# A change to a kernel

A Trainium2 kernel in raw Bass. Each change is traced through the code before it is run; then its result is given, and at the end why.

## The inputs

From the reference program:

~~~python
D_MODEL = 1024
BATCH = 1
SEQ = 256
DEPTH = 1
DEC_BATCH = 8
DEC_SEQ = 1
PAST_LEN = 1024
PAGE_SIZE = 128
HEAD_DIM = 64
NSA_HEADS = 8
NSA_GROUPS = 2
NSA_HPG = NSA_HEADS // NSA_GROUPS
CMP_BLK = 32
CMP_STRIDE = 16
SEL_BLK = 64
N_SEL = 16
WINDOW = 512
MOBA_HEADS = 8
MOBA_BLK = 256
MOBA_TOPK = 3
N_BUCKETS = 32
MAX_DISTANCE = 1024
PEER_HEADS = 8
PEER_N_KEYS = 128
PEER_HALF = 128
PEER_TOPK = 16
N_EXPERTS = PEER_N_KEYS * PEER_N_KEYS
NSA_QB = 64
MOBA_QB = 16
PEER_BLK = 256
DN_ALPHA = (2 * DEPTH) ** 0.25
DN_BETA = (8 * DEPTH) ** -0.25
LN_EPS = 1e-5
NEG = -1e30
SPLIT_SIZES = (NSA_HEADS * HEAD_DIM, 4 * NSA_GROUPS * HEAD_DIM, 2 * NSA_GROUPS * HEAD_DIM,
               3 * NSA_HEADS, MOBA_HEADS * HEAD_DIM, 2 * MOBA_HEADS * HEAD_DIM, 2 * D_MODEL)
N_IN = sum(SPLIT_SIZES)
kernel_name = 'hybrid_nsa_moba_peer_step'
_drawn_inputs = setup_inputs
def setup_inputs(seed: int = 0) -> dict:
    key = jax.random.key(seed)
    ks = jax.random.split(key, 24)
    f32 = jnp.float32
    n_pages = PAST_LEN // PAGE_SIZE
    n_pool = (DEC_BATCH * n_pages * 5) // 4
    win_len = min(WINDOW, PAST_LEN)
    def nrm(k, shape, scale):
        return jax.random.normal(k, shape, f32) * scale
    page_table = jax.random.permutation(ks[5], n_pool)[:DEC_BATCH * n_pages].reshape(DEC_BATCH, n_pages).astype(jnp.int32)
    return {
        'x_prompt': nrm(ks[0], (BATCH, SEQ, D_MODEL), 1.0),
        'x_sample': nrm(ks[1], (DEC_BATCH, DEC_SEQ, D_MODEL), 1.0),
        'cache_nsa': nrm(ks[2], (DEPTH, n_pool, PAGE_SIZE, 4, NSA_GROUPS, HEAD_DIM), 1.0),
        'cache_moba': nrm(ks[3], (DEPTH, n_pool, PAGE_SIZE, 2, MOBA_HEADS, HEAD_DIM), 1.0),
        'state_nsa_win': nrm(ks[4], (DEPTH, DEC_BATCH, win_len, 2, NSA_GROUPS, HEAD_DIM), 1.0),
        'page_table': page_table,
        'w_in': nrm(ks[6], (DEPTH, D_MODEL, N_IN), D_MODEL ** -0.5),
        'nsa_cmp_pe': nrm(ks[7], (DEPTH, 2, CMP_BLK, HEAD_DIM), 0.02),
        'nsa_cmp_w': nrm(ks[8], (DEPTH, 2, CMP_BLK, HEAD_DIM, HEAD_DIM), (CMP_BLK * HEAD_DIM) ** -0.5),
        'w_branch_a': nrm(ks[9], (DEPTH, NSA_HEADS * HEAD_DIM, D_MODEL), (NSA_HEADS * HEAD_DIM) ** -0.5),
        'w_branch_b': nrm(ks[10], (DEPTH, MOBA_HEADS * HEAD_DIM, D_MODEL), (MOBA_HEADS * HEAD_DIM) ** -0.5),
        'w_out': nrm(ks[11], (DEPTH, D_MODEL, D_MODEL), DN_BETA * D_MODEL ** -0.5),
        'ln1_g': 1.0 + nrm(ks[12], (DEPTH, D_MODEL), 0.02),
        'ln1_b': nrm(ks[13], (DEPTH, D_MODEL), 0.02),
        'peer_wq': nrm(ks[14], (DEPTH, D_MODEL, PEER_HEADS * 2 * PEER_HALF), D_MODEL ** -0.5),
        'peer_keys': nrm(ks[15], (DEPTH, PEER_HEADS, 2, PEER_N_KEYS, PEER_HALF), PEER_HALF ** -0.5),
        'peer_u': nrm(ks[16], (DEPTH, N_EXPERTS, D_MODEL), D_MODEL ** -0.5),
        'peer_v': nrm(ks[17], (DEPTH, N_EXPERTS, D_MODEL), DN_BETA),
        'ln2_g': 1.0 + nrm(ks[18], (DEPTH, D_MODEL), 0.02),
        'ln2_b': nrm(ks[19], (DEPTH, D_MODEL), 0.02),
        'rel_bias': nrm(ks[20], (N_BUCKETS, NSA_HEADS + MOBA_HEADS), 0.5),
    }
def setup_inputs(seed=0):
    import zlib
    import numpy as np
    out = dict(_drawn_inputs(seed))
    spreads = {}
    factors = {'nsa_cmp_pe': 3.829, 'ln2_g': 2.91, 'ln2_b': 2.842}
    for name, (base, spread) in spreads.items():
        noise = np.random.default_rng([zlib.crc32(name.encode()), seed]).standard_normal(out[name].shape)
        drawn = base * np.exp(spread * noise) if base else spread * noise
        out[name] = jnp.asarray(drawn.astype(out[name].dtype))
    for name, factor in factors.items():
        out[name] = (out[name] * factor).astype(out[name].dtype)
    return out
~~~

## The kernel

This version passes the check below. Parts that the changes do not touch are left out, as marked.

~~~python
import math
from contextlib import ExitStack
import concourse.bass as bass
from concourse import mybir
F32 = mybir.dt.float32
U32 = mybir.dt.uint32
I32 = mybir.dt.int32
ALU = mybir.AluOpType
ACT = mybir.ActivationFunctionType
AXX = mybir.AxisListType.X
P = 128
D = 1024
KD = D // P
TP = 256
NB = 8
T = TP + NB
HD = 64
# ... lines 18 to 22 left out
NCMP_D = PAST // 16 - 1
# ... lines 24 to 35 left out
W_MRG = W_CONV + 2
W_BRANCH = W_MRG + 16
W_OUT = W_BRANCH + 8
W_Q = W_OUT + 8
NW = W_Q + 16
RING = 8
PGRING = 3
PGW = 640
STRIP = 32
STRIPS = P // STRIP
UNROLL = 2
GROUPS = 8
HEAD_T = 2
SLOTS = 8
# ... lines 50 to 58 stand in the diff
C_HM = C_MASKC + 2
C_GSUM = C_HM + 8
C_SELB = C_GSUM + ROWS
C_IDX = C_SELB + 8
C_DIAG = C_IDX + 16
# ... lines 64 to 74 left out
def ring_slots():
    slots, before, loads, last, count = [], [], [], {}, {}
    for n in range(NW):
# ... lines 78 to 82 left out
        slot = n % RING if n < W_MRG else (n - W_MRG) % PGRING if n < W_BRANCH else (n - W_BRANCH + PGRING) % RING
# ... lines 84 to 87 left out
        last[slot] = n
# ... lines 89 to 91 left out
W_SLOT, W_BEFORE, W_LOADS = ring_slots()
# ... lines 93 to 105 left out
    def loose(self, ins):
        self.off += 1
        ins.then_inc(self.sem, 1)
    def settle(self):
        self.eng.wait_ge(self.sem, self.base + self.off)
    def enter(self, i, per, first=0):
        self.start, self.per = self.base + self.off, per
# ... lines 113 to 116 left out
def hybrid_layer(nc, a):
    ctx = ExitStack()
    with ctx:
# ... lines 120 to 124 left out
        x_n = sb("x_n", [P, 3, D])
# ... lines 126 to 128 left out
        ring = sb("ring", [P, RING, D])
        big = sb("big", [P, 16384])
        pg_r = sb("pg_r", [P, NPG * PGW])
        ps = ctx.enter_context(nc.psum_tensor("ps", [P, 8, 512], F32))
# ... lines 133 to 137 left out
        ident = cst[:, C_ID:C_ID + P]
        feat = feat_r[:, :].rearrange("p (n t) -> p n t", t=T)
        xT = xT_r[:, :].rearrange("p (k t) -> p k t", t=T)
# ... lines 141 to 145 left out
        xT2_flat = feat_r[:, T_KC * T:(T_KC + KD) * T]
        xT2 = xT2_flat.rearrange("p (k t) -> p k t", t=T)
        o_n = big[:, 0:2048].rearrange("p (t h d) -> p t h d", t=2, h=16)
        qz = big[:, 2048:3072].rearrange("p (m r t) -> p m r t", m=2, r=2)
        s_p = big[:, 3072:4608].rearrange("p (r c) -> p r c", r=2)
        pT = big[:, 4608:5376]
# ... lines 152 to 158 stand in the diff
        pw = big[0:ROWS, 2050:2563]
        pc = big[0:ROWS, 2563:2626]
        pTm = big[:, 2626:3138].rearrange("p (g r) -> p g r", r=ROWS)
        pTs = big[:, 3138:3650].rearrange("p (g r) -> p g r", r=ROWS)
        pTw = big[:, 3650:3906].rearrange("p (g r) -> p g r", r=ROWS)
        pTc = big[0:NCMP_D, 3906:3970]
# ... lines 165 to 167 left out
        oT = feat_r[:, 0:KD * T].rearrange("p (k t) -> p k t", t=T)
        kc_dk = sb("kc_dk", [P, NB * NCMP_D])
# ... lines 170 to 177 left out
        stats1 = sb("stats1", [P, 3, 12])
        mean_var = sb("mean_var", [P, 3, 2])
        dev1 = sb("dev1", [P, 2, 3])
        lnT = sb("lnT", [P, 2, KD])
# ... lines 182 to 187 left out
        qbd_a = qa_r[:, :].rearrange("p (b r) -> p b r", b=NB)
        ez = sb("ez", [P, 2 * ROWS + P])
        gz = sb("gz", [24, ROWS])
        pnz = sb("pnz", [NB, 4, 4 * NB])
        scores = feat_r[:, 0:4096]
# ... lines 193 to 202 stand in the diff
        oneh = kv_flat[:, 3088:3344]
        val = kv_flat[:, 3344:3376].rearrange("p (c k) -> p c k", c=2)
        idu = kv_flat[:, 3376:3408].bitcast(U32).rearrange("p (c k) -> p c k", c=2)
        idf = kv_flat[:, 3408:3440].rearrange("p (c k) -> p c k", c=2)
        fpos = kv_flat[:, 3440:3456].bitcast(U32)
        fi = kv_flat[:, 3456:3472].bitcast(U32)
# ... lines 209 to 233 left out
        w_used = sem("w_used")
# ... lines 235 to 252 left out
        od_mm, od_sb, oc_mm, or_sb, od_T, oTd_sb = (
            sem(n) for n in ("od_mm", "od_sb", "oc_mm", "or_sb", "od_T", "oTd_sb"))
        m_sb, mix_sb, ln_in, h_sb, hT_mm, hT_sb = (
            sem(n) for n in ("m_sb", "mix_sb", "ln_in", "h_sb", "hT_mm", "hT_sb"))
        keys_in, q_sb, sc_mm, sc_sb = (sem(n) for n in ("keys_in", "q_sb", "sc_mm", "sc_sb"))
# ... lines 258 to 260 left out
        uv_in = [sem(f"uv_in{i}") for i in range(SLOTS)]
# ... lines 262 to 264 left out
        nrm_sb, csh_sb = sem("nrm_sb"), sem("csh_sb")
        var_sb, std_sb = sem("var_sb"), sem("std_sb")
        mgate_sb, mixt_mm, mixt_sb, kev_sb = (sem(n) for n in ("mgate_sb", "mixt_mm", "mixt_sb", "kev_sb"))
# ... lines 268 to 272 left out
        brt_mm, m0_sb, out0_mm = (sem(n) for n in ("brt_mm", "m0_sb", "out0_mm"))
        q0_mm, q0_sb, sc0_mm, sc0_sb = (sem(n) for n in ("q0_mm", "q0_sb", "sc0_mm", "sc0_sb"))
        wo_in, lnT_in = [sem("wo_in0"), sem("wo_in1")], sem("lnT_in")
        out_w, out_kv, out_y = sem("out_w"), sem("out_kv"), sem("out_y")
        dve_own, pool_own, act_own = sem("dve_own"), sem("pool_own"), sem("act_own")
# ... lines 278 to 284 left out
        def load_values(eng, places, b):
            if b == 0:
                for half in range(2):
                    eng.wait_ge(kv_used[half], NB)
# ... lines 289 to 298 left out
        def _(sp):
            sp.dma_start(xT_r[:, :], a["xT"]).then_inc(xT_in, 16)
            def weight(n):
                if W_BEFORE[n] is not None:
                    sp.wait_ge(w_used, W_BEFORE[n] + 1)
                sp.dma_start(ring[:, W_SLOT[n], :], a["wall"][n]).then_inc(w_in[W_SLOT[n]], 16)
# ... lines 305 to 308 left out
            with sp.Fori(1, turns) as it:
                for j in range(RING):
                    sp.wait_ge(w_used, it * RING + (j + 1 - RING))
# ... lines 312 to 316 left out
            sp.wait_ge(w_used, W_CONV)
# ... lines 318 to 324 left out
            for half in range(2):
                if half == 0:
                    load_chunk(0, 0, 0, 0, None)
                    sp.dma_start(a["win_sample"][:, 0:511, :], a["win_state"][:, 1:512, :]).then_inc(out_w, 16)
                    sp.wait_ge(w_used, W_MRG)
# ... lines 330 to 336 left out
            sp.dma_start(xT2_flat, a["xT"]).then_inc(xT_in, 16)
# ... lines 338 to 345 left out
                        weight(W_MRG + i + PGRING)
            def load_out(c):
                sp.dma_start(w_out[c], a["wall"][W_OUT + 4 * c:W_OUT + 4 * c + 4].rearrange("n p k -> p n k")).then_inc(wo_in[c], 16)
            sp.wait_ge(od_mm, NB - 1)
# ... lines 350 to 358 stand in the diff
            sp.dma_start(lnT[:, :, :], a["ln1_T"]).then_inc(lnT_in, 16)
            for c in range(2):
                sp.dma_start(keysT[c], a["keysT"][:, 8 * c:8 * c + 8, :]).then_inc(keys_in, 16)
            for n in range(W_Q, W_Q + 2):
                weight(n)
            for i, nm in enumerate(("ln1_g", "ln1_b", "ln2_g", "ln2_b")):
                sp.dma_start(ln_rows[:, i, :], a[nm].broadcast_to([P, D])).then_inc(ln_in, 16)
# ... lines 366 to 368 left out
            sp.dma_start(h_scr, x_n[0:NB, 2, :]).then_inc(hs_out, 16)
            sp.wait_ge(hs_out, 16)
            sp.dma_start(h_rep, h_scr.unsqueeze(1).broadcast_to([NB, TOPK, D])).then_inc(hrep_in, 16)
            sp.wait_ge(sc_sb, 32)
# ... lines 373 to 385 left out
            sp.dma_start(a["y_prompt"][0:P, :], x_n[:, 0, :]).then_inc(out_y, 16)
            sp.wait_ge(y_sb, 2)
            sp.dma_start(a["y_prompt"][P:TP, :], x_n[:, 1, :]).then_inc(out_y, 16)
            sp.wait_ge(y_sb, 3)
            sp.dma_start(a["y_sample"], x_n[0:NB, 2, :]).then_inc(out_y, 16)
            sp.wait_ge(out_y, 48)
            sp.wait_ge(out_w, 16)
            sp.wait_ge(out_kv, 16 * 9)
        @block.gpsimd
        def _(pool):
# ... lines 396 to 402 left out
            pool.wait_ge(w_used, W_MRG)
# ... lines 404 to 408 left out
            def stage_q(j, first):
                for m, tile in ((0, T_QA), (1, T_QB)):
                    done = (qza_sb, qzb_sb)[m]
                    if not first:
                        pool.wait_ge(qk_mm, j * 4 + (m - 1))
                    for r in range(2):
                        pool.tensor_copy(qz[r * HD:(r + 1) * HD, m:m + 1, r, :],
                                         feat[r * HD:(r + 1) * HD, bass.ds(j + tile, 1), 0:TP]).then_inc(done, 1)
# ... lines 417 to 437 left out
            def fetch_turn(turn, half, idx_ap):
                zero = isinstance(turn, int) and turn == 0
                pool.tensor_copy(idx_r[:, half, :], idx_ap).then_inc(idx_st, 1)
                pool.wait_ge(idx_st, turn + 1)
                pool.sem_inc(idx_go, 1)
                for g in range(TURN_G):
                    if not zero:
                        pool.wait_ge(v_used, turn * SLOTS + (UNROLL * (g + 1) - SLOTS))
# ... lines 446 to 453 stand in the diff
                pool.wait_ge(e_sb, found(tt, h))
                pool.sem_inc(idx_go, 1)
                for i in range(HEAD_T):
                    fetch_turn(h * HEAD_T + (TURN0[tt] + i), i, eidx[:, tt, bass.ds(h * TOPK + i * SLOTS, SLOTS)])
# ... lines 458 to 464 left out
        def _(act):
            act.sem_inc(proj_sb, 2)
            act.wait_ge(pt_in, 16)
            with act.Fori(0, T_MRG // 2) as i:
                for j in range(2):
                    load_segment(act, i * 2 + (NB * NPG - 2 * (T_MRG // 2) + j), cta_in)
                    act.wait_ge(w_used, i * 2 + (j + 1))
                    nc.scalar.copy(feat[:, bass.ds(i * 2 + j, 1), :], ps[:, j:j + 1, 0:T]).then_inc(proj_sb, 1)
            act.wait_ge(w_used, T_MRG)
            nc.scalar.copy(feat[:, T_GATE, :], ps[:, 0, 0:T]).then_inc(proj_sb, 1)
# ... lines 475 to 481 left out
            for g in range(1, 12, 2):
# ... lines 483 to 487 left out
                nc.scalar.copy(dst, src if g < 8 else src[0:NB]).then_inc(kvt_a, 1)
            act.wait_ge(kvt_a, 6)
            act.wait_ge(kvt_v, 6)
            for tt in range(2):
                r = slice(tt * P, (tt + 1) * P)
                for nm, lo, hi in (("nsa_prompt", 0, 4), ("win_prompt", 4, 6), ("moba_prompt", 6, 14)):
                    act.dma_start(a[nm][r, :].rearrange("p (n c) -> p n c", c=P), kv_n[:, tt, lo:hi, :]).then_inc(out_kv, 16)
            act.dma_start(a["nsa_sample"].rearrange("p (n c) -> p n c", c=P), smp_n[:, 0:4, :]).then_inc(out_kv, 16)
            act.dma_start(a["moba_sample"].rearrange("p (n c) -> p n c", c=P), smp_n[:, 6:14, :]).then_inc(out_kv, 16)
            act.dma_start(a["win_sample"][:, 511, :].rearrange("p (n c) -> p n c", c=P), smp_n[:, 4:6, :]).then_inc(out_kv, 16)
            own = Chain(act, act_own)
            for c in range(2):
                act.wait_ge(w_used, W_CONV + c + 1)
                for g in range(2):
                    src, dst = slice((1 - g) * HD, (2 - g) * HD), slice(g * HD, (g + 1) * HD)
                    lo = 1 - g
                    nc.scalar.copy(other_p[dst, c, :], ps[src, 1 + c, 18 * g + lo:18 * g + lo + 17]).then_inc(csh_sb, 1)
# ... lines 505 to 519 left out
            def turn(u, s):
# ... lines 521 to 523 left out
                nc.scalar.copy(pT[0:rows, 0:n], ps[0:rows, 2, 0:n]).then_inc(pt_a, 1)
# ... lines 525 to 533 left out
            def merge_copy(i):
                n = W_MRG + i
                act.wait_ge(w_used, n + 1)
                if i < MRG_AHEAD:
                    nc.scalar.copy(feat[:, T_MRG + i, :], ps[:, MRG_BANK[i], 0:T]).then_inc(proj_sb, 1)
                else:
                    nc.scalar.activation(feat[:, T_MRG + i, :], ps[:, MRG_BANK[i], 0:T], ACT.Sigmoid).then_inc(proj_sb, 1)
            done = 0
# ... lines 542 to 555 left out
            def deviation(n):
                tt = n
                r = P if tt < 2 else NB
                act.wait_ge(var_sb, n + 3)
                nc.scalar.sqrt(stats[0:r, 15:16], stats[0:r, 14:15]).then_inc(std_sb, 1)
# ... lines 561 to 568 stand in the diff
            act.wait_ge(lnT_in, 16)
            features(0)
            def first_features(n):
                act.wait_ge(q0_mm, n + 1)
                if n >= 2:
                    act.wait_ge(sc0_mm, n - 1)
# ... lines 575 to 591 stand in the diff
                    act.wait_ge(sc_mm, n - 1)
                nc.scalar.copy(qT2[:, n % 2, P:T], ps[:, n % 2, P:T]).then_inc(q_sb, 1)
            def other_scores(n):
                act.wait_ge(sc_mm, n + 1)
                nc.scalar.copy(scores[:, 2048 + n * P:2048 + (n + 1) * P], ps[:, 2 + n % 2, P:2 * P]).then_inc(sc_sb, 1)
                nc.scalar.copy(scores_s[0:NB, n * P:(n + 1) * P], ps[0:NB, 2 + n % 2, 2 * P:3 * P]).then_inc(sc_sb, 1)
# ... lines 598 to 602 left out
            def weights(g, q, weight_of, sample=False):
                act.wait_ge(dot_sb, g * UNROLL + UNROLL)
                nc.scalar.activation(gel[:, q, :], dots[:, q, :], ACT.Gelu).then_inc(gel_sb, 1)
                if not (isinstance(g, int) and g < GROUPS):
                    act.wait_ge(v_used, g * UNROLL + (UNROLL - GROUPS * UNROLL))
# ... lines 608 to 614 left out
            def head_group(tt, h, q):
# ... lines 616 to 622 left out
                weights(h * GROUPS + (TURN_G * TURN0[tt] + q), q,
                        lambda s: gk[:, tt, bass.ds(h * TOPK + (q * UNROLL + s), 1)])
            def heads(tt, lo, hi):
                with act.Fori(lo, hi) as h:
                    own.enter(h, GROUPS * UNROLL, lo)
# ... lines 628 to 643 stand in the diff
                    other_features(OTHERS_AT[g - 1])
                if g - 2 in FIRST_AT:
# ... lines 646 to 656 stand in the diff
                head_group(0, 7, q)
            for q in range(GROUPS):
                head_group(1, 0, q)
            deviation(0)
            heads(1, 1, 7)
            for q in range(GROUPS):
# ... lines 663 to 669 left out
        def _(pe):
            mm, tp = nc.tensor.matmul, nc.tensor.transpose
            pe.wait_ge(xT_in, 16)
            def proj_body(it, tiles):
                for j in range(tiles):
# ... lines 675 to 678 left out
                    last.then_inc(w_used, 1)
# ... lines 680 to 704 left out
            for c in range(2):
                n = W_CONV + c
                pe.wait_ge(w_in[W_SLOT[n]], 16 * W_LOADS[n])
# ... lines 708 to 715 left out
                last.then_inc(w_used, 1)
# ... lines 717 to 727 left out
            def scores(u, j, s):
# ... lines 729 to 735 left out
                bank = 0
# ... lines 737 to 779 left out
            def decode_scores(c):
                half, b = divmod(c, NB)
# ... lines 782 to 791 left out
                at = b // 4 * STRIP
                mm(ps[at:at + STRIP, (6, 5)[half], :], qbd_a[:, b, at:at + STRIP], chunk[:, :, 512:640], start=b % 4 == 0, stop=b % 4 == 3,
                   tile_position=(0, at)).then_inc(kv_used[c % 2], 1)
# ... lines 795 to 819 left out
            mm(ps[0:ROWS, 4, 72:75], gz[:, :], cst[0:24, C_B24:C_B24 + 3], start=True, stop=True).then_inc(sd_mm, 1)
# ... lines 821 to 824 left out
            def merge_gate(i):
                n = W_MRG + i
                pe.wait_ge(w_in[W_SLOT[n]], 16 * W_LOADS[n])
# ... lines 828 to 833 left out
                last.then_inc(w_used, 1)
            pe.wait_ge(oT_v, 1)
            pe.wait_ge(imp_rd, 1)
            mm(ps[0:ROWS, 2, 0:NCMP_D], cst[0:ROWS, C_GSUM:C_GSUM + ROWS], pc, start=True, stop=True).then_inc(imp_mm, 1)
# ... lines 838 to 848 left out
            mm(ps[0:NB, 6, 328:344], cst[0:ROWS, C_SELB:C_SELB + 8], small[0:ROWS, 72:88], start=True, stop=True).then_inc(pnew_mm, 1)
            tp(ps[0:NCMP_D, 6, 256:320], pc, cst[0:ROWS, 0:ROWS]).then_inc(pdt_mm, 1)
# ... lines 851 to 854 left out
            def add_own(b):
                pe.wait_ge(od_sb, b + 1)
                mm(ps[0:4 * NB, 2, 0:P], cst[:, C_ZJ + 28 - 4 * b:C_ZJ + 60 - 4 * b], sel_n[:, b % 2, :], start=b == 0, stop=b == NB - 1)
                mm(ps[0:NB, 3, :], cst[:, C_ZE + 7 - b:C_ZE + 15 - b], sel_m[:, b % 2, :], start=b == 0, stop=b == NB - 1).then_inc(oc_mm, 1)
# ... lines 859 to 863 left out
            for b in range(NB):
# ... lines 865 to 886 left out
                mm(on, pTc[:, rb], vc_dn[:, b, :], start=False, stop=True).then_inc(od_mm, 1)
                if b:
                    add_own(b - 1)
                for i in MRG_BEHIND[b]:
                    merge_gate(i)
# ... lines 892 to 902 stand in the diff
            for n in range(8):
                w = W_BRANCH + n
# ... lines 905 to 911 stand in the diff
                last = tp(ps[:, 2, 288 + j * NB:288 + (j + 1) * NB], own_m[:, j * P:(j + 1) * P], ident[0:NB, 0:NB])
            last.then_inc(od_T, 1)
            pe.wait_ge(m0_sb, 8)
            for c in range(2):
                pe.wait_ge(wo_in[c], 16)
                for k in range(KD):
                    last = mm(ps[:, c, :], mT[:, k, first], w_out[c][:, :, k * P:(k + 1) * P], start=(k == 0), stop=(k == KD - 1))
                last.then_inc(out0_mm, 1)
            def rows_to_features(tt):
                r = P if tt < 2 else NB
                pe.wait_ge(nrm_sb, tt + 1)
# ... lines 923 to 929 stand in the diff
                for k in range(KD):
                    last = mm(ps[:, n % 2, cols], ring[:, W_SLOT[w], k * P:(k + 1) * P], xT[:, k, cols], start=(k == 0), stop=(k == KD - 1))
                last.then_inc(done, 1)
            def keys_of(n):
                return keysT[n // 8][:, n % 8, :]
            def first_query(n):
                w = W_Q + n
                pe.wait_ge(w_in[W_SLOT[w]], 16 * W_LOADS[w])
                if n >= 2:
                    pe.wait_ge(q0_sb, n - 1)
                features_times(n, first, q0_mm)
            def first_keys(n):
                pe.wait_ge(q0_sb, n + 1)
                if n >= 2:
# ... lines 944 to 968 stand in the diff
                if n >= 2:
# ... lines 970 to 976 stand in the diff
                    pe.wait_ge(mixt_sb, n - 1)
                for k in range(KD):
                    last = mm(ps[:, n % 2, others], w_out[n // 4][:, n % 4, k * P:(k + 1) * P], mT[:, k, others], start=(k == 0), stop=(k == KD - 1))
# ... lines 980 to 986 stand in the diff
                if n == 0:
                    pe.wait_ge(hT_sb, 3 * KD)
                if n >= 2:
                    pe.wait_ge(q_sb, n - 1)
                features_times(n, others, w_used)
            def other_keys(n):
                pe.wait_ge(q_sb, n + 1)
                if n >= 2:
                    pe.wait_ge(sc_sb, 2 * (n - 1))
# ... lines 996 to 1005 left out
            def add_rows(tt, h, q):
                for s in range(UNROLL):
                    slot = (q % TURN_G) * UNROLL + s
                    pe.wait_ge(diag_sb, h * TOPK + (SLOTS * TURN0[tt] + q * UNROLL + s + 1))
                    stop = isinstance(h, int) and s == UNROLL - 1 and (tt == 2 and q == TURN_G - 1 or h == 7 and q == GROUPS - 1)
                    for c in range(2):
                        row = uv_rows[:, slot, D + c * 512:D + (c + 1) * 512]
                        if tt < 2:
                            last = mm(ps[:, 4 + 2 * tt + c, :], diag[:, q, s, :], row, start=False, stop=stop)
                        else:
                            last = mm(ps[0:NB, c, :], diag[:, q, s, 0:NB], row, start=False, stop=stop)
                    last.then_inc(v_used, 1)
            pe.wait_ge(h_sb, 1)
# ... lines 1019 to 1035 stand in the diff
            pe.wait_ge(q0_sb, 16)
            pe.wait_ge(q_sb, 16)
            residual(2)
            for tt, lo in ((0, ITEM_HEADS), (1, 0)):
                with pe.Fori(lo, 7) as h:
                    for q in range(GROUPS):
# ... lines 1042 to 1047 left out
        def _(dve):
            own = Chain(dve, dve_own)
            v = nc.vector
            TT, TS, STT = v.tensor_tensor, v.tensor_scalar, v.scalar_tensor_tensor
# ... lines 1052 to 1079 left out
            for c in range(2):
                dve.wait_ge(csh_sb, 4 * (c + 1))
                half = [slice(g * HD, (g + 1) * HD) for g in range(2)]
# ... lines 1083 to 1085 left out
                for g in range(2):
                    dst = (kc_dk[:, :], vc_dT)[c].rearrange("p (b n) -> p b n", b=NB)
                    STT(dst[half[g]], ps[half[g], 4 + 2 * c + g, :].rearrange("p (b n) -> p b n", b=NB)[:, :, g:g + NCMP_D],
                        kc_p[half[g], c, 16:17], other[half[g], c, :, :], ALU.add, ALU.add).then_inc(comp_sb, 1)
# ... lines 1090 to 1098 left out
            def add_bias(u, j, s):
# ... lines 1100 to 1102 left out
                bank, b = 0, s % 2
# ... lines 1104 to 1123 left out
            def weigh(u, j, s):
# ... lines 1125 to 1148 left out
                else:
                    own(TT(o_part[:, :].rearrange("p (t r d) -> p t r d", t=2, r=2), src, wb, ALU.mult))
                    TT(out, out, o_part[:, :].rearrange("p (t r d) -> p t r d", t=2, r=2), ALU.add).then_inc(o_sb, 1)
            def key_half(half):
                dve.wait_ge(kv_used[1], 4 * (half + 1))
# ... lines 1154 to 1256 left out
            def own_columns(b):
                dve.wait_ge(od_mm, b + 1)
# ... lines 1259 to 1266 left out
            own.loose(v.tensor_copy(own_n, ps[0:4 * NB, 2, 0:P]))
            own.loose(v.tensor_copy(own_m, ps[0:NB, 3, :]))
            own.settle()
            v.engine_nop().then_inc(or_sb, 1)
            dve.wait_ge(mgate_sb, 1)
# ... lines 1272 to 1279 stand in the diff
                own(TT(mT[:, n, cols], mT[:, n, cols], mtmp[:, cols], ALU.add))
# ... lines 1281 to 1287 stand in the diff
            own.settle()
            v.engine_nop().then_inc(oTd_sb, 1)
# ... lines 1290 to 1296 stand in the diff
                half = slice(c * 512, (c + 1) * 512)
                dve.wait_ge(out0_mm, c + 1)
                own(STT(x_n[:, 0, half], x_n[:, 0, half], ALPHA, ps[:, c, :], ALU.mult, ALU.add))
                own.loose(v.bn_stats(stats1[:, 0, 6 * c:6 * c + 6], x_n[:, 0, half]))
            own.settle()
            own(v.bn_aggr(mean_var[:, 0, :], stats1[:, 0, :].rearrange("p (a b) -> p a b", a=2)))
            TS(dev1[:, 1, 0:1], mean_var[:, 0, 1:2], EPS, None, ALU.add).then_inc(var_sb, 1)
            gate_sum_others(0, 1)
# ... lines 1305 to 1311 stand in the diff
                    cols = slice(n * P, (n + 1) * P)
                    own.loose(STT(x_n[:, 1, cols], x_n[:, 1, cols], ALPHA, ps[:, 2 + n % 2, P:2 * P], ALU.mult, ALU.add))
# ... lines 1314 to 1336 stand in the diff
                own(TT(x_n[0:r, tt, :], x_n[0:r, tt, :], ln_rows[0:r, 1, :], ALU.add))
                dve.sem_inc(h_sb, 1)
            norms = [2]
            def layer_norm(tt, g, done, src=None):
# ... lines 1341 to 1347 left out
                TS(stats[0:r, 14:15], stats[0:r, 13:14], EPS, None, ALU.add).then_inc(var_sb, 1)
                dve.wait_ge(std_sb, norms[0] + 1)
# ... lines 1350 to 1353 left out
                TT(xr, xr, ln_rows[0:r, g + 1, :], ALU.add).then_inc(done, 1)
            def find(tt, h, part):
# ... lines 1356 to 1359 left out
                def largest(k):
# ... lines 1361 to 1364 left out
                    carry()
                    for i in halves:
                        own.loose(v.max_index(idu[0:r, i, k:k + 8], val[0:r, i, k:k + 8], rest[0:r, i, :]))
                    own.settle()
# ... lines 1369 to 1374 stand in the diff
                    carry()
                    for i in halves:
                        own.loose(v.match_replace(rest[0:r, i, :], val[0:r, i, 0:8], rest[0:r, i, :], -3.0e38))
                    own.settle()
                elif part == 1:
# ... lines 1380 to 1411 left out
            def normalise(tt, h, count):
                r, c = (P, 0) if tt < 2 else (ROWS_S, 1)
                dve.wait_ge(gexp_sb, count)
                own(v.reciprocal(gsum[0:r, c:c + 1], gsum[0:r, c:c + 1]))
                own(TS(gk[0:r, tt, bass.ds(h * TOPK, TOPK)], bexp[0:r, c, :], gsum[0:r, c:c + 1], None, ALU.mult))
                dve.sem_inc(nm_sb, 1)
            def dot(g, q, turn, hrow):
                if not (isinstance(g, int) and g < GROUPS):
                    dve.wait_ge(gel_sb, g + (1 - GROUPS))
                for s in range(UNROLL):
                    slot = (q % TURN_G) * UNROLL + s
                    dve.wait_ge(uv_in[slot], turn * 16 + 16)
                    v.tensor_tensor_reduce(out=uv_rows[:, slot, 0:D], in0=uv_rows[:, slot, 0:D], in1=hrow, scale=1.0, scalar=0.0,
                                           op0=ALU.mult, op1=ALU.add, accum_out=dots[:, q, s:s + 1]).then_inc(dot_sb, 1)
            def head(tt, h, before, after, scored={}):
                for q in range(GROUPS):
# ... lines 1428 to 1437 stand in the diff
                        if (h, q) == (2, 4):
                            layer_rows(2)
                    for job in before.get(q, ()):
                        find(*job)
                    dot(h * GROUPS + (TURN_G * TURN0[tt] + q), q, h * HEAD_T + (TURN0[tt] + q // TURN_G), x_n[:, tt, :])
                    for job in after.get(q, ()):
                        normalise(*job)
            def steady(tt, h):
                head(tt, h, {0: [(tt, h + 1, 2)], 1: [(tt, h + 1, 3)], 6: [(tt, h + 2, 0)], 7: [(tt, h + 2, 1)]},
                     {6: [(tt, h + 1, h + (NH + 3) if tt else h + 2)]}, {} if tt else {6: h * 2 + 6})
            def heads(tt, lo, hi, per):
                with dve.Fori(lo, hi) as h:
                    own.enter(h, per, lo)
                    steady(tt, h)
                own.leave(hi - lo)
# ... lines 1453 to 1475 stand in the diff
            head(0, 7, {0: [(1, 0, 2)], 1: [(1, 0, 3)], 2: [(2, 0, 0)], 3: [(2, 0, 1)], 4: [(2, 0, 2)], 5: [(2, 0, 3)],
                        6: [(1, 1, 0)], 7: [(1, 1, 1)]}, {6: [(1, 0, NH + 1)], 7: [(2, 0, FOUND_S)]})
            at = own.base + own.off
            steady(1, 0)
            per = own.base + own.off - at
# ... lines 1481 to 1530 left out
def kernel(**inputs):
# ... lines 1532 to 1537 left out
    cols = lambda lo, n: w[:, lo:lo + n]
# ... lines 1539 to 1548 left out
    branch = np.concatenate([wa, i["w_branch_b"][0]], axis=0)
    wall = np.concatenate([tiles(w_feat)[:T_MRG], conv.reshape(2, P, D), tiles(w_feat)[T_MRG:], tiles(branch), tiles(i["w_out"][0]), tiles(i["peer_wq"][0])], axis=0)
# ... lines 1551 to 1602 left out
~~~

## The check

Each version is built for the chip and then run in the instruction-level simulator with its race detector on. The run must end, and the outputs must be finite and agree with the reference within bounds. A version can fail by a data race, a semaphore race, a deadlock, NaN or inf, wrong values, a read of memory that it has not written, or a refusal by the build. The simulator fills memory that was never written with NaN and refuses most reads of bytes that still belong to an earlier tile. The race detector takes semaphore waits and drains, with what follows from them, as order. Queue order serves between TensorE's matmuls and transposes, except in the row-tile case below; on another engine it does not order a compute instruction's write after an earlier compute instruction's read, whatever the distance. It also counts as data races, when nothing orders them, two engines on one PSUM bank and 32-partition quadrant, reads included; two matmuls from different row tiles of one tiling mode into one bank and quadrant; and two Pool instructions in which different Q7 cores both read or both write the same 16 partitions, the cores being counted from each operand's start partition. A wait on an engine's compute instruction covers its earlier compute instructions. Most reads of SBUF or PSUM bytes last written under another tensor's name are refused, padding included.

## Change 1, to the kernel above

~~~diff
--- before.py
+++ after.py
@@ -50,9 +50,10 @@
 TURN_G = SLOTS // UNROLL
 TURN0 = (0, P // 8, P // 4)
 TURNS = P // 4 + 1
-FIRST_AT = {15: 8, 16: 9, 19: 10, 20: 11, 23: 12, 24: 13, 25: 14, 26: 15}
-OTHERS_AT = {11: 0, 12: 1, 13: 2, 14: 3, 17: 4, 18: 5, 21: 6, 22: 7, **{19 + n: n for n in range(8, 16)}}
-ITEM_HEADS = 5
+FIRST_AT = {1: 4, 2: 5, 8: 6, 10: 7, 19: 8, 20: 9, 22: 10, 25: 11, 28: 12, 30: 13, 33: 14, 36: 15}
+OTHERS_AT = {16: 0, 17: 1, 18: 2, 21: 3, 24: 4, 26: 5, 29: 6, 32: 7, 35: 8, 37: 9, 38: 10, 40: 11, 41: 12, 42: 13, 44: 14, 45: 15}
+ITEM_HEADS = 6
+BRANCH_BANK = (4, 6, 2, 4, 6, 2, 0, 4)
 C_ID = 0
 C_ONE = C_ID + P
 C_MASKC = C_ONE + P
@@ -152,7 +153,7 @@
         biasd = big[:, 5376:7426].rearrange("p (m k) -> p m k", m=2)
         win_v = big[:, 8192:12288].rearrange("p (b c d) -> p b c d", b=NB, c=4)
         win_k = big[:, 12288:16384].rearrange("p (b k) -> p b k", b=NB)
-        w_out = [big[:, at:at + 4 * D].rearrange("p (n k) -> p n k", n=4) for at in (12288, 8192)]
+        w_out = [big[:, at:at + 4 * D].rearrange("p (n k) -> p n k", n=4) for at in (8192, 12288)]
         pm = big[:, 0:1025]
         psl = big[0:ROWS, 1025:2050]
         half0 = pg_r[:, 4096:5120].rearrange("p (n k) -> p n k", k=512)
@@ -193,10 +194,11 @@
         scores_s = feat_r[:, 6144:8192]
         keysT = (feat_r[:, 16 * T:16 * T + D].rearrange("p (n k) -> p n k", n=8), pg_r[:, 4096:5120].rearrange("p (n k) -> p n k", n=8))
         h_rep = feat_r[:, 8192:9216]
+        early = xT[:, :, P:2 * P]
         kv_flat = kv_n[:, :, :, :].rearrange("p t n c -> p (t n c)")
         diag = kv_flat[:, 0:2048].rearrange("p (g s k) -> p g s k", g=GROUPS, s=UNROLL)
         mtmp = kv_flat[:, 1256:1256 + T]
-        mixT = kv_flat[:, 1520:1520 + 2 * T].rearrange("p (r t) -> p r t", r=2)
+        mixT = kc_dk[:, 0:2 * (T - P)].rearrange("p (r t) -> p r t", r=2)
         qT2 = kv_flat[:, 2048:2048 + 2 * T].rearrange("p (r t) -> p r t", r=2)
         rest = kv_flat[:, 2576:2832].rearrange("p (c k) -> p c k", c=2)
         cand = kv_flat[:, 2832:3088]
@@ -350,9 +352,9 @@
             for n in range(W_BRANCH, W_OUT):
                 weight(n)
             sp.wait_ge(win_mm, 1)
+            load_out(1)
+            sp.wait_ge(od_mm, NB)
             load_out(0)
-            sp.wait_ge(od_mm, NB)
-            load_out(1)
             sp.wait_ge(out_kv, 16 * 9)
             sp.dma_start(x_n[:, 0:2, :], a["x_prompt"].rearrange("(t p) d -> p t d", p=P)).then_inc(x_in, 16)
             sp.dma_start(x_n[0:NB, 2, :], a["x_sample"]).then_inc(x_in, 16)
@@ -446,8 +448,8 @@
                         pool.sem_inc(idx_go, 1)
                     for s in range(UNROLL):
                         slot = g * UNROLL + s
-                        if zero and slot == SLOTS // 2:
-                            pool.wait_ge(w_used, W_Q)
+                        if zero and slot in (4, 6):
+                            pool.wait_ge(w_used, W_OUT + 4 * (slot // 2 - 1))
                         off = bass.IndirectOffsetOnAxis(ap=idx_r[:, half, slot:slot + 1], axis=0)
                         pool.indirect_dma_start(uv_rows[:, slot, :], None, a["peer_uv"], off).then_inc(uv_in[slot], 16)
             def rows_of_head(tt, h):
@@ -561,8 +563,8 @@
             def features(tt):
                 act.wait_ge(hT_mm, tt + 1)
                 r = P if tt < 2 else NB
-                for k in range(KD):
-                    nc.scalar.activation(xT[:, k, tt * P:tt * P + r], ps[:, (2, 6, 0)[tt] + k // 4, (k % 4) * P:(k % 4) * P + r], ACT.Identity,
+                for k in range(KD if tt else KD // 2):
+                    nc.scalar.activation(xT[:, k, tt * P:tt * P + r], ps[:, (0, 6, 0)[tt] + k // 4, (k % 4) * P:(k % 4) * P + r], ACT.Identity,
                                          bias=lnT[:, 1, k:k + 1], scale=lnT[:, 0, k:k + 1]).then_inc(hT_sb, 1)
             act.wait_ge(var_sb, 1)
             nc.scalar.sqrt(dev1[:, 0, 0:1], dev1[:, 1, 0:1]).then_inc(std_sb, 1)
@@ -575,17 +577,8 @@
                 nc.scalar.copy(qT2[:, n % 2, 0:P], ps[:, n % 2, 0:P]).then_inc(q0_sb, 1)
             def first_scores(n):
                 act.wait_ge(sc0_mm, n + 1)
-                at = rest[:, n, :] if n < 2 else scores[:, n * P:(n + 1) * P]
+                at = rest[:, n, :] if n < 2 else early[:, n, :] if n < 8 else scores[:, n * P:(n + 1) * P]
                 nc.scalar.copy(at, ps[:, 2 + n % 2, 0:P]).then_inc(sc0_sb, 1)
-            first_features(0)
-            first_features(1)
-            first_scores(0)
-            first_scores(1)
-            first_features(2)
-            for n in range(3, 8):
-                first_features(n)
-                first_scores(n - 1)
-            first_scores(7)
             def other_features(n):
                 act.wait_ge(w_used, W_Q + n + 1)
                 if n >= 2:
@@ -628,16 +621,28 @@
                     for q in range(GROUPS):
                         head_group(tt, h, q)
                 own.leave(hi - lo)
+            first_features(0)
+            first_features(1)
+            first_scores(0)
+            first_scores(1)
+            first_features(2)
+            first_features(3)
             expert_exps(1, 0)
-            act.wait_ge(out_kv, 16 * 9)
-            for n in range(8):
+            first_scores(2)
+            first_scores(3)
+            def mix_features(n):
                 act.wait_ge(w_used, W_OUT + n + 1)
                 if n >= 2:
                     act.wait_ge(mixt_mm, n - 1)
-                nc.scalar.copy(mixT[:, n % 2, P:T], ps[:, n % 2, P:T]).then_inc(mixt_sb, 1)
-            act.wait_ge(mixt_mm, 8)
+                nc.scalar.copy(mixT[:, n % 2, :], ps[:, n % 2, P:T]).then_inc(mixt_sb, 1)
+            act.wait_ge(out_kv, 16 * 9)
+            for n in range(6):
+                mix_features(n)
             for g in range(ITEM_HEADS * GROUPS):
                 head_group(0, *divmod(g, GROUPS))
+                if g == 0:
+                    mix_features(6)
+                    mix_features(7)
                 if g - 1 in FIRST_AT:
                     first_features(FIRST_AT[g - 1])
                 if g - 1 in OTHERS_AT:
@@ -646,11 +651,12 @@
                     first_scores(FIRST_AT[g - 2])
                 if g - 2 in OTHERS_AT:
                     other_scores(OTHERS_AT[g - 2])
-                if g == GROUPS:
+                if g == GROUPS + 3:
                     act.wait_ge(var_sb, 2)
                     nc.scalar.sqrt(dev1[:, 0, 1:3], dev1[:, 1, 1:3]).then_inc(std_sb, 1)
-                if g == GROUPS + 2:
+                if g == GROUPS + 6:
                     features(1)
+                if g == GROUPS + 7:
                     features(2)
             heads(0, ITEM_HEADS, 7)
             for q in range(GROUPS):
@@ -892,11 +898,11 @@
             add_own(NB - 1)
             pe.wait_ge(od_sb, NB)
             pe.wait_ge(proj_sb, T_MRG + 2 + 16)
-            def branch(n, cols, done):
+            def branch(n, cols, bank, done):
                 w = W_BRANCH + n
                 for m in range(2):
                     for k in range(4):
-                        last = mm(ps[:, 4 + 2 * (n % 2) + m, cols], ring[:, W_SLOT[w], (m * 4 + k) * P:(m * 4 + k + 1) * P], oT[:, m * 4 + k, cols],
+                        last = mm(ps[:, bank + m, cols], ring[:, W_SLOT[w], (m * 4 + k) * P:(m * 4 + k + 1) * P], oT[:, m * 4 + k, cols],
                                   start=(k == 0), stop=(k == 3))
                 last.then_inc(done, 1)
             first, others = slice(0, P), slice(P, T)
@@ -905,7 +911,7 @@
                 pe.wait_ge(w_in[W_SLOT[w]], 16 * W_LOADS[w])
                 if n >= 2:
                     pe.wait_ge(m0_sb, n - 1)
-                branch(n, first, brt_mm)
+                branch(n, first, 4 + 2 * (n % 2), brt_mm)
             pe.wait_ge(or_sb, 1)
             tp(ps[:, 2, 256:256 + 4 * NB], own_n, ident[0:4 * NB, 0:4 * NB])
             for j in range(NPAIR):
@@ -923,7 +929,7 @@
                 for half in range(2):
                     for i in range(4):
                         k = half * 4 + i
-                        last = tp(ps[:, (2, 6, 0)[tt] + half, i * P:i * P + r], x_n[0:r, tt, k * P:(k + 1) * P], ident[0:r, 0:r])
+                        last = tp(ps[:, (0, 6, 0)[tt] + half, i * P:i * P + r], x_n[0:r, tt, k * P:(k + 1) * P], ident[0:r, 0:r])
                 last.then_inc(hT_mm, 1)
             def features_times(n, cols, done):
                 w = W_Q + n
@@ -944,25 +950,33 @@
                     pe.wait_ge(sc0_sb, n - 1)
                 mm(ps[:, 2 + n % 2, first], qT2[:, n % 2, first], keys_of(n), start=True, stop=True).then_inc(sc0_mm, 1)
             pe.wait_ge(oTd_sb, 1)
-            for n in range(8):
-                if n >= 2:
-                    pe.wait_ge(m_sb, n - 1)
-                branch(n, others, w_used)
-                if n == 2:
-                    rows_to_features(0)
-                if n == 5:
-                    pe.wait_ge(hT_sb, KD)
-                    first_query(0)
-                    first_query(1)
-                if n == 6:
-                    pe.wait_ge(keys_in, 32)
-                    first_keys(0)
-                    first_keys(1)
-            for n in range(2, 8):
-                first_query(n)
-                if n > 2:
-                    first_keys(n - 1)
-            first_keys(7)
+            def other_branch(n):
+                if n in (3, 4, 7):
+                    pe.wait_ge(m_sb, n - 2 if n < 7 else 4)
+                branch(n, others, BRANCH_BANK[n], w_used)
+            other_branch(0)
+            other_branch(1)
+            rows_to_features(0)
+            other_branch(2)
+            pe.wait_ge(hT_sb, KD)
+            first_query(0)
+            first_query(1)
+            pe.wait_ge(keys_in, 32)
+            pe.wait_ge(m_sb, 3)
+            first_keys(0)
+            first_keys(1)
+            other_branch(3)
+            other_branch(4)
+            pe.wait_ge(sc0_sb, 2)
+            other_branch(5)
+            first_query(2)
+            first_query(3)
+            pe.wait_ge(q0_sb, 4)
+            other_branch(6)
+            other_branch(7)
+            pe.wait_ge(m_sb, 6)
+            first_keys(2)
+            first_keys(3)
             pe.wait_ge(m_sb, 8)
             def mix_rows(n):
                 pe.wait_ge(mixt_sb, n + 1)
@@ -970,7 +984,7 @@
                     pe.wait_ge(mix_sb, n - 1)
                 for tt in (1, 2):
                     r = P if tt < 2 else NB
-                    last = tp(ps[0:r, 2 + n % 2, tt * P:(tt + 1) * P], mixT[:, n % 2, tt * P:tt * P + r], ident)
+                    last = tp(ps[0:r, 2 + n % 2, tt * P:(tt + 1) * P], mixT[:, n % 2, (tt - 1) * P:(tt - 1) * P + r], ident)
                 last.then_inc(mixt_mm, 1)
             for n in range(8):
                 if n >= 2:
@@ -980,7 +994,6 @@
                 last.then_inc(w_used, 1)
                 if n:
                     mix_rows(n - 1)
-            mix_rows(7)
             def other_query(n):
                 w = W_Q + n
                 pe.wait_ge(w_in[W_SLOT[w]], 16 * W_LOADS[w])
@@ -1019,17 +1032,23 @@
             residual(0)
             for g in range(ITEM_HEADS * GROUPS):
                 add_rows(0, *divmod(g, GROUPS))
-                if g == GROUPS + 1:
-                    pe.wait_ge(mix_sb, 8)
+                if g == 0:
+                    mix_rows(7)
+                if g == GROUPS + 5:
                     rows_to_features(1)
+                if g == GROUPS + 6:
                     rows_to_features(2)
                 if g - 1 in FIRST_AT:
+                    pe.wait_ge(sc_sb, 2 * sum(at < g - 1 for at in OTHERS_AT))
                     first_keys(FIRST_AT[g - 1])
                 if g - 1 in OTHERS_AT:
+                    pe.wait_ge(sc0_sb, 4 + sum(at < g - 1 for at in FIRST_AT))
                     other_keys(OTHERS_AT[g - 1])
                 if g in FIRST_AT:
+                    pe.wait_ge(q_sb, sum(at < g for at in OTHERS_AT))
                     first_query(FIRST_AT[g])
                 if g in OTHERS_AT:
+                    pe.wait_ge(q0_sb, 4 + sum(at < g for at in FIRST_AT))
                     other_query(OTHERS_AT[g])
             pe.wait_ge(h_sb, 3)
             residual(1)
@@ -1272,8 +1291,7 @@
             dve.wait_ge(proj_sb, T_MRG + 2 + 16)
             dve.wait_ge(out_kv, 16 * 9)
             first, others = slice(0, P), slice(P, T)
-            def gate_sum(n, cols, done):
-                bank = 4 + 2 * (n % 2)
+            def gate_sum(n, cols, bank, done):
                 own.loose(TT(mT[:, n, cols], ps[:, bank, cols], feat[:, T_MRG + n, cols], ALU.mult))
                 own.loose(TT(mtmp[:, cols], ps[:, bank + 1, cols], feat[:, T_MRG + 8 + n, cols], ALU.mult))
                 own.settle()
@@ -1281,7 +1299,7 @@
                 dve.sem_inc(done, 1)
             for n in range(8):
                 dve.wait_ge(brt_mm, n + 1)
-                gate_sum(n, first, m0_sb)
+                gate_sum(n, first, 4 + 2 * (n % 2), m0_sb)
             dve.wait_ge(od_T, 1)
             own.loose(v.tensor_copy(oT[:, 0:4, TP:T], ps[:, 2, 256:256 + 4 * NB].rearrange("p (b k) -> p k b", k=4)))
             own.loose(v.tensor_copy(oT[:, 4:8, TP:T], ps[:, 2, 288:288 + 4 * NB].rearrange("p (k b) -> p k b", b=NB)))
@@ -1290,7 +1308,7 @@
             def gate_sum_others(lo, hi):
                 for n in range(lo, hi):
                     dve.wait_ge(w_used, W_BRANCH + n + 1)
-                    gate_sum(n, others, m_sb)
+                    gate_sum(n, others, BRANCH_BANK[n], m_sb)
             own(v.memset(mean_var[:, :, :], 1.0))
             dve.wait_ge(x_in, 32)
             for c in range(2):
@@ -1305,7 +1323,12 @@
             dve.wait_ge(std_sb, 1)
             own(v.reciprocal(dev1[:, 1, 0:1], dev1[:, 0, 0:1]))
             TS(x_n[:, 0, :], x_n[:, 0, :], mean_var[:, 0, 0:1], dev1[:, 1, 0:1], ALU.subtract, ALU.mult).then_inc(nrm_sb, 1)
-            gate_sum_others(1, 8)
+            gate_sum_others(1, 2)
+            dve.wait_ge(lnT_in, 16)
+            dve.wait_ge(hT_mm, 1)
+            for k in range(KD // 2, KD):
+                TS(xT[:, k, 0:P], ps[:, 1, (k % 4) * P:(k % 4 + 1) * P], lnT[:, 0, k:k + 1], lnT[:, 1, k:k + 1], ALU.mult, ALU.add).then_inc(hT_sb, 1)
+            gate_sum_others(2, 3)
             def mix_others(lo, hi):
                 for n in range(lo, hi):
                     dve.wait_ge(mixt_mm, n + 1)
@@ -1314,23 +1337,23 @@
                     own.loose(STT(x_n[0:NB, 2, cols], x_n[0:NB, 2, cols], ALPHA, ps[0:NB, 2 + n % 2, 2 * P:3 * P], ALU.mult, ALU.add))
                     own.settle()
                     dve.sem_inc(mix_sb, 1)
-            def other_stats():
-                for tt in (1, 2):
-                    r = P if tt < 2 else NB
-                    for half in range(2):
-                        own.loose(v.bn_stats(stats1[0:r, tt, 6 * half:6 * half + 6], x_n[0:r, tt, half * 512:(half + 1) * 512]))
+            def row_stats(tt):
+                r = P if tt < 2 else NB
+                for half in range(2):
+                    own.loose(v.bn_stats(stats1[0:r, tt, 6 * half:6 * half + 6], x_n[0:r, tt, half * 512:(half + 1) * 512]))
                 own.settle()
+            def other_variances():
                 for tt in (1, 2):
                     r = P if tt < 2 else NB
                     own.loose(v.bn_aggr(mean_var[0:r, tt, :], stats1[0:r, tt, :].rearrange("p (a b) -> p a b", a=2)))
                 own.settle()
                 TS(dev1[:, 1, 1:3], mean_var[:, 1:3, 1], EPS, None, ALU.add).then_inc(var_sb, 1)
-            def norm_others():
-                dve.wait_ge(std_sb, 2)
-                own(v.reciprocal(dev1[:, 1, 1:3], dev1[:, 0, 1:3]))
-                for tt in (1, 2):
-                    r = P if tt < 2 else NB
-                    TS(x_n[0:r, tt, :], x_n[0:r, tt, :], mean_var[0:r, tt, 0:1], dev1[0:r, 1, tt:tt + 1], ALU.subtract, ALU.mult).then_inc(nrm_sb, 1)
+            def norm_rows(tt):
+                if tt == 1:
+                    dve.wait_ge(std_sb, 2)
+                    own(v.reciprocal(dev1[:, 1, 1:3], dev1[:, 0, 1:3]))
+                r = P if tt < 2 else NB
+                TS(x_n[0:r, tt, :], x_n[0:r, tt, :], mean_var[0:r, tt, 0:1], dev1[0:r, 1, tt:tt + 1], ALU.subtract, ALU.mult).then_inc(nrm_sb, 1)
             def layer_rows(tt):
                 r = P if tt < 2 else NB
                 own(TT(x_n[0:r, tt, :], x_n[0:r, tt, :], ln_rows[0:r, 0, :], ALU.mult))
@@ -1369,6 +1392,8 @@
                 if part == 0:
                     if tt == 2:
                         own(v.tensor_copy(rest[0:r, :, :].rearrange("p c k -> p (c k)"), scores_s[0:r, 0:256]))
+                    elif tt == 0 and isinstance(h, int) and 1 <= h < 4:
+                        own(v.tensor_copy(rest[0:r, :, :], early[0:r, 2 * h:2 * h + 2, :]))
                     elif tt or not isinstance(h, int) or h:
                         own(v.tensor_copy(rest[0:r, :, :].rearrange("p c k -> p (c k)"), scores[0:r, bass.ds(h * 256 + tt * 2048, 256)]))
                     largest(0)
@@ -1428,10 +1453,15 @@
                     if q in scored:
                         dve.wait_ge(sc0_sb, scored[q])
                     if tt == 0 and isinstance(h, int):
-                        if (h, q) == (1, 0):
-                            other_stats()
-                        if (h, q) == (1, 1):
-                            norm_others()
+                        if (h, q) == (1, 2):
+                            row_stats(1)
+                        if (h, q) == (1, 3):
+                            row_stats(2)
+                            other_variances()
+                        if (h, q) == (1, 4):
+                            norm_rows(1)
+                        if (h, q) == (1, 5):
+                            norm_rows(2)
                         if (h, q) == (2, 3):
                             dve.wait_ge(hT_mm, 3)
                             layer_rows(1)
@@ -1453,23 +1483,39 @@
             dve.wait_ge(sc0_sb, 2)
             for part in range(4):
                 find(0, 0, part)
+            gate_sum_others(3, 8)
             own(TS(alpha_id, ident, ALPHA, None, ALU.mult))
             dve.wait_ge(ln_in, 64)
             dve.wait_ge(hT_mm, 1)
             layer_rows(0)
             normalise(0, 0, 1)
-            mix_others(0, 2)
             dve.wait_ge(sc0_sb, 4)
             find(0, 1, 0)
-            mix_others(2, 5)
+            mix_others(0, 2)
+            dot(0, 0, 0, x_n[:, 0, :])
+            mix_others(2, 4)
             find(0, 1, 1)
-            mix_others(5, 8)
+            dot(1, 1, 0, x_n[:, 0, :])
+            mix_others(4, 6)
+            find(0, 1, 2)
+            dot(2, 2, 0, x_n[:, 0, :])
+            mix_others(6, 8)
+            dot(3, 3, 0, x_n[:, 0, :])
+            find(0, 1, 3)
+            dot(4, 4, 1, x_n[:, 0, :])
+            dve.wait_ge(sc0_sb, 6)
+            find(0, 2, 0)
+            dot(5, 5, 1, x_n[:, 0, :])
+            normalise(0, 1, 2)
+            find(0, 2, 1)
+            dot(6, 6, 1, x_n[:, 0, :])
+            dot(7, 7, 1, x_n[:, 0, :])
+            steady(0, 1)
+            head(0, 2, {0: [(0, 3, 2)], 1: [(0, 3, 3)], 7: [(0, 4, 0), (0, 4, 1)]}, {6: [(0, 3, 4)]}, {7: 10})
             at = own.base + own.off
-            steady(0, 0)
+            steady(0, 3)
             per = own.base + own.off - at
-            steady(0, 1)
-            steady(0, 2)
-            heads(0, 3, 6, per)
+            heads(0, 4, 6, per)
             dve.wait_ge(sc_sb, 32)
             head(0, 6, {0: [(0, 7, 2)], 1: [(0, 7, 3)], 6: [(1, 0, 0)], 7: [(1, 0, 1)]}, {6: [(0, 7, NH)]})
             dve.wait_ge(ss_in, 16)
~~~

### Trace

1. The diff, in order.
- Constants: new FIRST_AT, OTHERS_AT, ITEM_HEADS 6, BRANCH_BANK.
- `w_out` halves swap places in `big`; SP swaps `load_out` order.
- `early` is a view of xT columns 128:256; `mixT` moves to `kc_dk`.
- Pool: waits on w_used at slots 4 and 6.
- ACT: `features(0)` does 4 of 8 tiles, bank 0; early scores go to `early`; mix copies 6 and 7 follow group 0; features(1)/(2) at g=14/15.
- PE: branch banks, a new interleave of branches, queries and keys; mix_rows(7) at g=0; `pe.wait_ge(mix_sb, 8)` removed; waits added around items.
- DVE: half of features(0); gate sums 3 to 7 after find(0,0); mix, find and dot interleaved; statistics and norms moved to head 1.

2. Item tables. Length is 6*8 = 48 groups; the last other item is at 45, its scores at g=47, so all run. Ring slot reuse: W_Q+8 takes the slot of W_Q+0, freed by other_query(0) at g=16; first_query(8) is at 19. Pairs (other n, first n+8): 17/20, 18/22, 21/25, 24/28, 26/30, 29/33, 32/36. Each release comes earlier. First queries 4 to 7 are at 1, 2, 8, 10, before other 4 at 24. Closed.

3. w_out and the gathers. `load_out(1)` fills big 12288:16384 (win_k) after win_mm; `load_out(0)` fills 8192:12288 (win_v) after `od_mm, NB`. With 2048 columns per slot, slots 4 and 5 cover 8192:12288 and wait W_OUT+4, the end of mix matmuls 0 to 3; slots 6 and 7 wait W_OUT+8. The row-0 uses of w_out come earlier on PE. Closed.

4. mixT. kc_dk has 8*63 = 504 columns; mixT needs 2*136 = 272. The tensor name is kc_dk both times, and ACT waits `w_used, W_OUT + n + 1`, later than PE's decode work. mix_rows indexes 0:128 and 128:136, inside 136. mtmp (kv columns 1256:1520) overlaps diag groups 4 and 5, but gate sums precede every dot on DVE and ACT waits dot_sb. Closed.

5. Banks of the early PE section. features(0) uses banks 0/1 after nrm_sb 1, so DVE's reads of out0 there are over. ACT reads bank 0, DVE bank 1, in total 4+4 = 8 increments of hT_sb; PE waits KD = 8 before first_query(0). Branch 2 uses banks 2/3; first_keys(0) waits m_sb 3. Branch 3 (bank 4) waits m_sb 1, branch 4 (bank 6) m_sb 2, branch 5 (bank 2) sc0_sb 2, branch 6 (bank 0) q0_sb 4, branch 7 (bank 4) m_sb 4, first_keys(2) m_sb 6. Each names the last reader. Closed.

6. `early` against features(1). Does ACT overwrite xT 128:256 before DVE reads scores 6 and 7? DVE reads them in find(0,3,0), in steady(0,1) at q=6, before dot 14. ACT runs features(1) after head_group g=14, whose `act.wait_ge(dot_sb, g * UNROLL + UNROLL)` asks for 30, met only by dot 14. Score 7 is copied by ACT at g=12 and DVE waits sc0_sb 8. Closed.

7. Is there a cycle around mix? ACT does mix copies 0 to 5, then head_group 0, needing dot 0. DVE reaches dot 0 after mix_others(0,2), needing mixt_mm 2. PE's mix_rows(6) waits mixt_sb 7 (ACT after group 0) and mix_sb 5. DVE gives 5 in mix_others(4,6), needing mixt_mm 6, which needs mixt_sb 6 and mix_sb 4, both available. mix_rows(7), at g=0, needs diag of group 0, mixt_sb 8 and mix_sb 6. DVE's mix_others(6,8) then gets mixt_mm 8. Slot 6 needs only w_used W_Q, sent before mix_rows(6). No cycle in the printed lines.

8. The removed `mix_sb, 8` wait. mix_rows(n) writes bank 2+n%2: n=6 bank 2, n=7 bank 3. DVE reads them in mix_others(6,8), `ps[:, 2 + n % 2, P:2 * P]`, and signals mix_sb 7 and 8. The last mix_sb wait on PE is in mix_rows(7): `pe.wait_ge(mix_sb, n - 1)`, value 6, which covers only tiles 0 to 5. What next writes bank 2?
- FIRST_AT has 1: 4. At g=1 PE issues first_query(4) into bank 0: ACT's read of mix 6 there is covered by mixt_sb 8. Safe.
- At g=2, `if g - 1 in FIRST_AT` waits sc_sb 0, then first_keys(4): q0_sb 5, sc0_sb 3, then a matmul into `ps[:, 2 + n % 2, first]`, bank 2, all 128 partitions.

9. Does another chain cover the DVE read of tile 6? At g=2 PE has waited diag_sb up to 0*16+2*2+1+1 = 6, hence ACT's head_group 2, hence dot_sb 6, hence DVE dot(2, 2, ...). q0_sb 5 comes from first_features(4), which ACT runs in iteration g=2 after head_group 2, again dot_sb 6. sc0_sb 3 is older. The DVE order is `dot(2, 2, 0, ...)`, then `mix_others(6, 8)`, then `dot(3, 3, 0, ...)`. A wait on dot 2 covers instructions before it, not mix_others(6) after it. The chain through dot 3 would cover it, but PE meets group 3's diag only at g=3. The mix loop's waits carry no later DVE value either. The part of `weights` left out makes diag on ACT; what is known of its inputs (dot, gel, gk of head 0) requires nothing after dot 2.

10. So PE's write of bank 2 columns 0:128 and DVE's reads of bank 2 columns 128:256 (and 256:384 on partitions 0:8) are unordered. The Trainium skill's PSUM page says a TensorE write and a VectorE access to the same bank and quadrant collide even at disjoint columns. first_keys(5), bank 3, at g=3 is safe, because diag of group 3 needs dot 3, after mix_sb 8.

11. Remaining places. rows_to_features(1) at g=13 uses banks 6/7 after nrm_sb 2; rows_to_features(2) at g=14 uses banks 0/1, whose last readers (first_features 6, 7) ran by ACT g=11, covered by diag of g=14. other_query(0) waits hT_sb 24. At g=20 first_keys(8) waits sc_sb 6, three others at 16, 17, 18. These close.

12. Weighing: no deadlock, stale read or value fault shows. One bank pair is left open by the removed wait: first_keys(4) against mix_others(6). The missing order exists on every schedule, even where time happens to separate the two. The forecast is a data race on PSUM bank 2. The residual doubt is an unseen wait inside `weights` or `head_group`.

Verdict before the run: it fails with a data race (chance of passing: 10 in 100).

### Result

The version failed with a data race.

~~~text
PsumBankConflict: PSUM bank conflict (core 0): PE WRITE(ps) and the earlier DVE READ(ps) both use PSUM bank 2, partitions 0-31, and nothing orders them: the earlier instruction is DVE instruction #420 and engine PE is only synchronized with DVE instructions through #418.
Prior Instruction I-7250 : DVE TensorScalarPtr out=[dt.float32@x_n_set+2816:[[3072, 8], [1, 128]]] in=[dt.float32@x_n_set+2816:[[3072, 8], [1, 128]], 1.189207115002721, dt.float32@ps_set+1280:[[4096, 8], [1, 128]]] op0=AluOpType.mult reverse0=False op1=AluOpType.add reverse1=False apply_transpose=False is_tensor_scalar_addr=False is_scalar_tensor_tensor=True is_tensor_tensor_scan=False negate_second_output=False  update:S[dve_own]++1
Current Instruction I-5428 :  PE Matmult wait:S[sc0_sb]>=3 out=[dt.float32@ps_set+1024:[[4096, 128], [1, 128]]] in=[dt.float32@feat_r_set+4736:[[10296, 128], [1, 128]], dt.float32@kv_n_set+2048:[[3584, 128], [1, 128]]] start_tensor_calc=True stop_tensor_calc=True tile_size=(128, 128) tile_position=(0, 0)  update:S[sc0_mm]++1
~~~

## Trying a fix

Steps 8 to 10 found this fault: PE's matmul waiting `sc0_sb` >= 3 is `first_keys(4)`; DVE #420 is a tile 6 read in bank 2, while PE's order reaches only #418. PE must wait for `mix_sb` after `mix_rows(7)` and before that write.

~~~diff
--- before.py
+++ after.py
@@ -1035,4 +1035,6 @@
                 if g == 0:
                     mix_rows(7)
+                if g == 2:
+                    pe.wait_ge(mix_sb, 8)
                 if g == GROUPS + 5:
                     rows_to_features(1)
~~~

At g=2 the wait puts both DVE reads of tile 6, and those of tile 7, before `first_keys(4)`. The new risk is a cycle: DVE reaches count 8 after dot 2 and `mixt_mm` 8, and PE issued `mix_rows(7)` at g=0, so nothing behind the wait is needed. Value 8 is all that `mix_sb` ever counts. A second fault in the moved work or in left-out lines could still show. Chance of passing: 80 in 100.

The patched version passed the check.

The run confirms that the wait at `g == 2` removes the conflict and brings no cycle; the patched version was not run on a chip. It cures the fault and keeps the change's order of instructions on each engine. Count 7 would cover tile 6; count 8 also holds PE's `first_keys(4)` for tile 7, giving up that overlap. Moving `mix_others(6, 8)` ahead of `dot(2, 2, ...)` would also supply the order through group 2's diag, untried.

## Why change 1 failed

The rule is in the message and on the Trainium skill's PSUM page: a TensorE write and a VectorE read of the same bank and quadrant collide, even at disjoint columns. A chip would be harmed if the accesses overlap in time. Before the change, `pe.wait_ge(mix_sb, 8)` at `g == GROUPS + 1` preceded the first key item in that loop, `other_keys(0)` at g=12.

The trace in hindsight. Steps 8 to 10 decided it.

Step 7 is false in one number: "DVE gives 5 in mix_others(4,6), needing mixt_mm 6". Tile 4 waits `mixt_mm` n + 1 = 5; 6 belongs to tile 5. The absence of a cycle is unaffected. Step 1 is loose in saying that statistics and norms moved to head 1: they already stood there at q=0 and q=1, and change 1 moved them to q=2 to 5. Nothing rests on it.

Step 3 rested on the placement of `uv_rows` in `big`, a left-out line, and step 9 on the unseen part of `weights`. The message settles the doubt of step 9, and the patched version, which adds just the missing wait, passed.

To carry over. When a wait on the last reads of a PSUM bank is removed, or matmuls are moved forward into that bank, find the last instruction of the reading engine that the remaining waits cover before the next write there, and check in that engine's printed order that the bank's last read is not after it.
